# A change to a kernel

A Trainium2 kernel in Tile. Each change is traced through the code before it is run; then its result is given, and at the end why.

## The inputs

From the reference program:

~~~python
D_MODEL = 1024
BATCH = 1
SEQ = 512
DEPTH = 2
CHUNK = 64
N_MIXERS = 2
N_SB_LAYERS = (DEPTH + 1) // 2
N_RG_LAYERS = DEPTH // 2
SB_HEADS = 16
SB_HEAD_DIM = D_MODEL // SB_HEADS
Q_BLOCK = 128
RG_WIDTH = D_MODEL
RG_BLOCKS = 16
RG_BLOCK_DIM = RG_WIDTH // RG_BLOCKS
RG_CONV = 4
RG_C = 8.0
D_FF = 4 * D_MODEL
EPS = 1e-6
kernel_name = 'hybrid_stickbreak_rglru_encoder'
_drawn_inputs = setup_inputs
def setup_inputs(seed: int = 0) -> dict:
    key = jax.random.key(seed)
    ks = jax.random.split(key, 20)
    f32 = jnp.float32
    res_scale = (2.0 * DEPTH) ** -0.5
    x = jax.random.normal(ks[0], (BATCH, SEQ, D_MODEL), f32)
    norm_mix = 1.0 + 0.02 * jax.random.normal(ks[1], (DEPTH, D_MODEL), f32)
    norm_mlp = 1.0 + 0.02 * jax.random.normal(ks[2], (DEPTH, D_MODEL), f32)
    mlp_w1 = jax.random.normal(ks[3], (DEPTH, D_MODEL, D_FF), f32) * D_MODEL ** -0.5
    mlp_w2 = jax.random.normal(ks[4], (DEPTH, D_FF, D_MODEL), f32) * (D_FF ** -0.5 * res_scale)
    sb_w_qkv = jax.random.normal(ks[5], (N_SB_LAYERS, D_MODEL, 3 * D_MODEL), f32) * D_MODEL ** -0.5
    sb_w_o = jax.random.normal(ks[6], (N_SB_LAYERS, D_MODEL, D_MODEL), f32) * (D_MODEL ** -0.5 * res_scale)
    rg_w_in = jax.random.normal(ks[7], (N_RG_LAYERS, D_MODEL, 2 * RG_WIDTH), f32) * D_MODEL ** -0.5
    rg_conv_w = jax.random.normal(ks[8], (N_RG_LAYERS, RG_CONV, RG_WIDTH), f32) * RG_CONV ** -0.5
    rg_conv_b = 0.01 * jax.random.normal(ks[9], (N_RG_LAYERS, RG_WIDTH), f32)
    rg_w_a = jax.random.normal(ks[10], (N_RG_LAYERS, RG_BLOCKS, RG_BLOCK_DIM, RG_BLOCK_DIM), f32) * RG_BLOCK_DIM ** -0.5
    rg_b_a = 0.01 * jax.random.normal(ks[11], (N_RG_LAYERS, RG_WIDTH), f32)
    rg_w_x = jax.random.normal(ks[12], (N_RG_LAYERS, RG_BLOCKS, RG_BLOCK_DIM, RG_BLOCK_DIM), f32) * RG_BLOCK_DIM ** -0.5
    rg_b_x = 0.01 * jax.random.normal(ks[13], (N_RG_LAYERS, RG_WIDTH), f32)
    u = jax.random.uniform(ks[14], (N_RG_LAYERS, RG_WIDTH), f32, 0.9, 0.999)
    s = u ** (1.0 / RG_C)
    rg_lambda = jnp.log(s) - jnp.log1p(-s)
    rg_w_o = jax.random.normal(ks[15], (N_RG_LAYERS, RG_WIDTH, D_MODEL), f32) * (RG_WIDTH ** -0.5 * res_scale)
    norm_final = 1.0 + 0.02 * jax.random.normal(ks[16], (D_MODEL,), f32)
    return {'x': x, 'norm_mix': norm_mix, 'norm_mlp': norm_mlp, 'mlp_w1': mlp_w1, 'mlp_w2': mlp_w2,
            'sb_w_qkv': sb_w_qkv, 'sb_w_o': sb_w_o, 'rg_w_in': rg_w_in, 'rg_conv_w': rg_conv_w,
            'rg_conv_b': rg_conv_b, 'rg_w_a': rg_w_a, 'rg_b_a': rg_b_a, 'rg_w_x': rg_w_x,
            'rg_b_x': rg_b_x, 'rg_lambda': rg_lambda, 'rg_w_o': rg_w_o, 'norm_final': norm_final}
def setup_inputs(seed=0):
    import zlib
    import numpy as np
    out = dict(_drawn_inputs(seed))
    spreads = {}
    factors = {'norm_mix': 4.687,
     'norm_mlp': 3.514,
     'rg_conv_b': 13.136,
     'rg_b_a': 64.0,
     'rg_b_x': 51.19,
     'norm_final': 8.1}
    for name, (base, spread) in spreads.items():
        noise = np.random.default_rng([zlib.crc32(name.encode()), seed]).standard_normal(out[name].shape)
        drawn = base * np.exp(spread * noise) if base else spread * noise
        out[name] = __import__('jax').numpy.asarray(drawn.astype(out[name].dtype))
    for name, factor in factors.items():
        out[name] = (out[name] * factor).astype(out[name].dtype)
    return out
~~~

## The kernel

This version passes the check below. Parts that the changes do not touch are left out, as marked.

~~~python
from contextlib import ExitStack, nullcontext
from itertools import chain, count, islice
import numpy as np
import concourse.bass as bass
import concourse.tile as tile
from concourse import mybir
from concourse.masks import make_identity
from concourse._compat import with_exitstack
F32 = mybir.dt.float32
BF16 = mybir.dt.bfloat16
F32R = mybir.dt.float32r
AF = mybir.ActivationFunctionType
ALU = mybir.AluOpType
PSUM = bass.MemoryType.PSUM
P = 128
S = 512
D = 1024
# ... lines 18 to 20 left out
HD = 64
# ... lines 22 to 43 left out
R4 Pc4 b3 m1 T0 t3 s2 xc6 E0 E1 fz4 T1 fz6 h3 Pc5 az3 n4 d0 b4 jz3 m2 ac7 t4 E2 T2 jc7 d1 Pz2 n5 q0 d2
h4 az4 l3 W4 k0 fz5 q1 az6 G3 q2 z2 W5 X4 Pc6 b5 k1 fz7 g0 l4 g2 xz4 jz6 t5 g1 fo0 G4 s3 n6 Pz3 y1 h5 y0
# ... lines 46 to 50 left out
EARLY = 5
# ... lines 52 to 68 left out
):
    nc = tc.nc
    V, A, G, PE = nc.vector, nc.scalar, nc.gpsimd, nc.tensor
    small = ctx.enter_context(tc.tile_pool(name="small", bufs=1))
    const = ctx.enter_context(tc.tile_pool(name="const", bufs=1))
    wpool = ctx.enter_context(tc.tile_pool(name="wpool", bufs=4))
    work = ctx.enter_context(tc.tile_pool(name="work", bufs=2))
    psum = ctx.enter_context(tc.tile_pool(name="psum", bufs=2, space=PSUM))
    TAGS = ("acc", "acc", "t", "t", "o", "o")
    turn = [0]
    def bank(tag=None):
        if tag is None:
            tag = TAGS[turn[0] % len(TAGS)]
            turn[0] += 1
        return psum.tile([P, S], F32, tag=tag, name=f"ps_{tag}")
    def f(ap):
        return ap.bitcast(F32)
    colt = const.tile([P, cols.shape[1]], F32, tag="colt", name="colt")
    def col(name):
        o, n = COLS[name]
        return colt[:, o : o + n]
    dense_ones = work.tile([P, S], BF16, tag="sq", name="dense_ones")
    V.memset(dense_ones[:, :P], 1.0)
    ones = const.tile([P, P], F32, tag="ones", name="ones")
    V.memset(ones, 1.0)
    ident = const.tile([P, P], F32, tag="ident", name="ident")
    make_identity(nc, ident)
    eps_t = small.tile([P, 16], F32, tag="eps", name="eps_t")[:, :1]
    V.memset(eps_t, EPS)
    xgh = const.tile([P, C, S], F32R, tag="xgh", name="xgh")
    xgl = const.tile([P, C, S], F32R, tag="xgl", name="xgl")
    bh = const.tile([P, C, S], F32R, tag="bh", name="bh")
    bl = const.tile([P, C, S], F32R, tag="bl", name="bl")
    def halves(gname, c, xc):
        g = col(gname)[:, c : c + 1]
        A.activation(xgh[:, c, :], xc, AF.Identity, scale=g)
        return V.scalar_tensor_tensor(
            xgl[:, c, :], xc, g, f(xgh[:, c, :]), ALU.mult, ALU.subtract
        )
    def inv_rms(ps):
        r = work.tile([P, S], F32, tag="r", name="r")
        A.activation(r, ps, AF.Sqrt, bias=eps_t, scale=1.0 / D)
        V.reciprocal(r, r)
        return r
    class Squares:
        def __init__(self):
            self.begun = False
        def chunk(self, c, xc, last=None, pool=None, e=V):
            if not self.begun:
                self.begun = True
                self.acc = work.tile([P, S], F32, tag="r", name="ssq")
                A.activation(self.acc, xc, AF.Square)
            else:
                sq = (pool or work).tile([P, S], F32, tag="sq", name="sq")
                A.activation(sq, xc, AF.Square)
                with tc.issue_after(last.ins) if last else nullcontext():
                    self.last = e.tensor_tensor(self.acc, self.acc, sq, ALU.add)
        def inv_rms(self):
            ps = bank("z")
            PE.matmul(ps, ones, self.acc, start=True, stop=True)
            return inv_rms(ps)
        def inv_squares(self, ps):
            for t in range(S // P):
                PE.matmul(
                    ps[:, t : t + 1], self.acc[:, t * P : (t + 1) * P], ones[:, 0:1],
                    start=True, stop=True,
                )
            n = S // P
            rr = small.tile([P, 2 * n], F32, tag="rr", name="rr")
            V.tensor_scalar(rr[:, :n], ps[:, :n], 1.0 / D, EPS, ALU.mult, ALU.add)
            V.reciprocal(rr[:, :n], rr[:, :n])
            V.tensor_scalar(rr[:, n:], rr[:, :n], -1.0, None, ALU.mult)
            return rr
    ROOM, UP_AT, V_AT = 64, 16, 48
    def half_slab(pool, tag, at=0):
        if pool is not wpool:
            return pool.tile([P, C, P], F32R, tag=tag, name=tag)
        t = pool.tile([P, C * P + ROOM], F32R, tag=tag, name=tag)
        return t[:, at : at + C * P].rearrange("p (c f) -> p c f", c=C)
    def slab_parts(src, cuts, at=0):
        raw = wpool.tile([P, C, P], F32, tag="raw", name="raw", bufs=3)
        wh = half_slab(wpool, "wh", at)
        wl = half_slab(wpool, "wl", at)
        def fetch(i, queue=nc.sync):
            k = slice(*cuts[i : i + 2])
            queue.dma_start(out=raw[:, k, :], in_=src[:, k, :])
        def part(i, high=A.copy):
            k = slice(*cuts[i : i + 2])
            if high:
                high(wh[:, k, :], raw[:, k, :])
            if high == V.tensor_copy:
                return
            V.tensor_tensor(wl[:, k, :], raw[:, k, :], f(wh[:, k, :]), ALU.subtract)
        return wh, wl, fetch, part
    wpools, rawpools = [wpool], [wpool]
    slabs, loads = count(), count()
    behind = [None]
    def slab(src, cut=1, ks=range(C), at=0):
        raws = rawpools[next(loads) % len(rawpools)]
        raw = raws.tile([P, C, P], F32, tag="raw", name="raw", bufs=3 if raws is wpool else 1)
        k = slice(ks.start, ks.stop)
        nc.sync.dma_start(out=raw[:, k, :], in_=src[:, k, :])
        pool = wpools[next(slabs) % len(wpools)]
        wh = half_slab(pool, "wh", at)
        wl = half_slab(pool, "wl", at)
        for i in range(cut):
            k = slice(ks.start + i * len(ks) // cut, ks.start + (i + 1) * len(ks) // cut)
            A.copy(wh[:, k, :], raw[:, k, :])
            with tc.issue_after(behind[0]) if behind[0] else nullcontext():
                V.tensor_tensor(wl[:, k, :], raw[:, k, :], f(wh[:, k, :]), ALU.subtract)
        return wh, wl
    def three(ps, ah, al, wh, wl, start, stop):
        PE.matmul(ps, wh, ah, start=start, stop=False)
        PE.matmul(ps, wl, ah, start=False, stop=False)
        PE.matmul(ps, wh, al, start=False, stop=stop)
    def dense(src, ah, al, tag=None, halves=None, ks=range(C), ps=None):
        wh, wl = halves or slab(src, ks=ks)
        ps = bank(tag) if ps is None else ps
        for k in ks:
            three(ps, ah[:, k, :], al[:, k, :], wh[:, k, :], wl[:, k, :], k == ks[0], k == ks[-1])
        return ps
    def beside(ws, ah, al, pss, at, ks=range(C)):
        for i, k in enumerate(ks):
            if i in at:
                at[i]()
            for ps, (wh, wl) in zip(pss, ws):
                three(ps, ah[:, k, :], al[:, k, :], wh[:, k, :], wl[:, k, :], i == 0, i == C - 1)
    ctx.enter_context(tc.manual_schedule(engines={mybir.EngineType.PE}))
    lams = {
        n: small.tile([P, C], F32, tag=f"lam_{n}", name=n)
        for n in ("ab", "pp", "den", "s1", "s2", "pl", "c8", "c4")
    }
    c8, c4 = lams["c8"], lams["c4"]
    def softplus():
        ab, pp, den, s1, s2, pl, _, _ = lams.values()
        lam = col("lam")
        sigmoid = yield
        V.tensor_scalar(ab, lam, -1.0, None, ALU.mult)
        V.tensor_tensor(ab, ab, lam, ALU.max)
        with tc.issue_after(sigmoid.ins):
            A.activation(pp, ab, AF.Sigmoid, scale=-1.0)
        with tc.issue_after((yield).ins):
            V.tensor_scalar(den, pp, -1.0, 2.0, ALU.mult, ALU.add)
        V.reciprocal(den, den)
        V.tensor_tensor(s1, pp, den, ALU.mult)
        V.tensor_tensor(s2, s1, s1, ALU.mult)
        V.tensor_scalar(pl, s2, 1.0 / 17, 1.0 / 15, ALU.mult, ALU.add)
        for n in (13, 11, 9, 7, 5, 3, 1):
            V.tensor_tensor(pl, pl, s2, ALU.mult)
            V.tensor_scalar(pl, pl, 1.0 / n, None, ALU.add)
        V.tensor_tensor(pl, pl, s1, ALU.mult)
        V.tensor_scalar(den, lam, -1.0, 0.0, ALU.mult, ALU.max)
        V.scalar_tensor_tensor(c8, pl, 2.0, den, ALU.mult, ALU.add)
        V.tensor_scalar(c4, c8, RG_C * 0.5, None, ALU.mult)
        V.tensor_scalar(c8, c8, -RG_C, None, ALU.mult)
        yield
    soft = softplus()
    next(soft)
    NB = S // P
    PAIRS = H // 2
    half = [slice(0, HD), slice(HD, P)]
    so, early = {}, {}
    home = ctx.enter_context(tc.tile_pool(name="home", bufs=1))
    HOMES = (*(("keep", 4),) * 4, *(("w3", 3),) * 3, ("osum", 1))
    def home_tile(tag, n, name):
        return home.tile([P, S], F32, tag=tag, name=name, bufs=n)
    with ExitStack() as actx:
        hp = actx.enter_context(tc.tile_pool(name="hp", bufs=2))
        sp = actx.enter_context(tc.tile_pool(name="sp", bufs=1))
        later = sp.tile([P, S], F32, tag="later", name="later")
        G.memset(later, 0.0)
        G.affine_select(
            later[:, S - P :], later[:, S - P :], pattern=[[-1, P]], compare_op=ALU.is_gt,
            fill=1.0, base=0, channel_multiplier=1,
        )
        lasts = []
        for i in range(2):
            both = []
            for nm in ("h", "l"):
                t = sp.tile([P, 2 * P], F32R, tag=f"last{nm}{i}", name=f"last{nm}{i}")
                G.memset(f(t[:, :P]), 0.0)
                both.append(t)
            lasts.append(both)
        scans = []
        for i in range(3):
            sc = sp.tile([P, S + 1], F32, tag=f"scan{i}", name=f"scan{i}")
            G.memset(sc[:, S : S + 1], 1.0)
            scans.append(sc)
        q, kh, kl, v, w = {}, {}, {}, {}, {}
        norm = {}
        def stacked(tag, parts):
            both = []
            for j in range(2):
                t = hp.tile([P, S], F32R, tag=f"{tag}{j}", name=f"{tag}{j}")
                for a, part in zip(half, parts):
                    nc.sync.dma_start(out=f(t[a, :]), in_=f(part[half[j], :]))
                both.append(t)
            return both
        def parted(x, tag):
            xh = hp.tile([P, S], F32R, tag=f"{tag}h", name=f"{tag}h", bufs=1)
            xl = hp.tile([P, S], F32R, tag=f"{tag}l", name=f"{tag}l", bufs=1)
            A.copy(xh, x)
            V.tensor_tensor(xl, x, f(xh), ALU.subtract)
            return xh, xl
        def q_halves(pair, ps):
            q[pair] = stacked("q", parted(ps, "x"))
        def first_halves(pq, pk):
            qh, ql = parted(pq, "x")
            h = hp.tile([P, S], F32R, tag="th", name="th", bufs=3)
            l = hp.tile([P, S], F32R, tag="tl", name="tl", bufs=3)
            A.copy(h, pk)
            V.tensor_tensor(l, pk, f(h), ALU.subtract)
            q[0], kh[0], kl[0] = [], [], []
            for j in range(2):
                for tag, two, to in (("q", (qh, ql), q), ("kh", (h, h), kh), ("kl", (l, l), kl)):
                    t = hp.tile([P, S], F32R, tag=f"{tag}{j}", name=f"{tag}{j}")
                    for a, part in zip(half, two):
                        nc.sync.dma_start(out=f(t[a, :]), in_=f(part[half[j], :]))
                    to[0].append(t)
        def k_halves(pair, ps):
            ks = hp.tile([P, S], F32, tag="ks", name="ks", bufs=1)
            V.tensor_tensor(ks, ps, norm["r"], ALU.mult)
            h, l = parted(ks, "x")
            kh[pair] = stacked("kh", (h, h))
            kl[pair] = stacked("kl", (l, l))
        def xg_step(ps, k, wh, wl):
            three(ps, xgh[:, k, :], xgl[:, k, :], wh[:, k, :], wl[:, k, :], k == 0, k == C - 1)
        def qk_steps(i, pair, then, halves=None, tag="acc", ps=None, k0=0):
            if halves is None:
                with tc.issue_after(norm["copy"].ins):
                    halves = slab(w_qk[i, pair], CUT)
            wh, wl = halves
            ps = ps or bank(tag)
            for k in range(k0, C):
                xg_step(ps, k, wh, wl)
                if k == C - 1:
                    then(pair, ps)
                yield
        warm = bank("z")
        for _ in range(WARM):
            PE.matmul(warm[:, :P], dense_ones[:, :P], dense_ones[:, :P], start=True, stop=True)
        xcs = [home_tile(tag, n, "x0") for tag, n in HOMES]
        parts = [slab_parts(w_qk[i, 0], (0, 2, 4, 6, 8)) for i in range(2)]
        parts += [slab_parts(w_qk[i, 1], (0, 4, 8)) for i in range(2)]
        parts += [slab_parts(w_v[0, i], (0, 4, 8), V_AT) for i in range(2)]
        first = [bank(tag) for tag in ("acc", "acc", "t")]
        sums = hp.tile([P, S], F32, tag="early", name="ssq")
        odd = hp.tile([P, S], F32, tag="ks", name="odd", bufs=1)
        sqs = [sums, odd, *(sc[:, :S] for sc in scans)]
        sqs += [work.tile([P, S], F32, tag=tag, name="sq") for tag in ("sq", "sq", "r")]
        others = {getattr(mybir.EngineType, e) for e in ("Activation", "DVE", "Pool", "SP")}
        with tc.manual_schedule(engines=others):
            A.dma_start(out=colt, in_=cols)
            parts[1][2](0, A)
            A.activation(small.tile([P, 1], F32, tag="rt", name="early", bufs=2), eps_t, AF.Sqrt)
            for c in range(C):
                nc.sync.dma_start(out=xcs[c], in_=xT[:, c, :])
                if c in (0, 2, 4, 6):
                    for j in range(2 if c else 1):
                        parts[j][2](c // 2)
                if c in (1, 7):
                    parts[2][2](c // 7)
            for j in range(3, 6):
                for i in range(2):
                    parts[j][2](i)
            def first_products():
                units = [(0, k) for k in range(C)]
                for k, at in enumerate((2, 3, 5, 7)[:AHEAD]):
                    units.insert(at, (2, k))
                for j, k in units:
                    for n, (low, y) in enumerate(((0, xgh), (0, xgl), (1, xgh))):
                        for i in ((0, 1) if j == 0 else (j,)):
                            PE.matmul(
                                first[i], parts[i][low][:, k, :], y[:, k, :], start=k == n == 0,
                                stop=k == C - 1 and n == 2,
                            )
                first_halves(*first[:2])
            parts[0][3](0, V.tensor_copy)
            for kind, c in START:
                if kind == "p":
                    first_products()
                elif kind == "x":
                    halves("mix0", c, xcs[c])
                elif (kind, c) == ("q", 0):
                    parts[0][3](c, None)
                elif kind != "s":
                    parts["qknm".index(kind)][3](c)
                else:
                    A.activation(sqs[c], xcs[c], AF.Square)
                    if c:
                        V.tensor_tensor(sums, sums, sqs[c], ALU.add)
        def inverse():
            pc = bank("z")
            for t in range(NB):
                PE.matmul(
                    pc[:, t : t + 1], sums[:, t * P : (t + 1) * P], ones[:, 0:1],
                    start=True, stop=True,
                )
            rc, rp, rn = (small.tile([P, NB], F32, tag=n, name=n) for n in ("rc", "rp", "rn"))
            diag = work.tile([P, S], F32, tag="sq", name="diag")
            with tc.high_priority():
                norm["root"] = A.activation(rc, pc[:, :NB], AF.Sqrt, bias=eps_t, scale=1.0 / D)
                V.reciprocal(rc, rc)
                with tc.issue_after(norm["root"].ins):
                    A.activation(
                        small.tile([P, 1], F32, tag="rt", name="early", bufs=2), eps_t, AF.Sigmoid
                    )
                for t in range(NB):
                    ts = slice(t * P, (t + 1) * P)
                    V.tensor_scalar(diag[:, ts], ident, rc[:, t : t + 1], None, ALU.mult)
                V.tensor_scalar(rp, rc, SCALE, None, ALU.mult)
                V.tensor_scalar(rn, rc, -SCALE, None, ALU.mult)
            norm.update(rc=rc, rp=rp, rn=rn)
            yield
            pr = bank("z")
            PE.matmul(pr, ones, diag, start=True, stop=True)
            r = work.tile([P, S], F32, tag="r", name="r")
            with tc.high_priority():
                norm["copy"] = A.copy(r, pr)
            norm["r"] = r
            yield
        def v_steps(m, tags=("acc",) * NB):
            if m:
                ws = [slab(w_v[m, i], CUT, at=V_AT) for i in range(2)]
            else:
                ws = [u[:2] for u in parts[4:]]
                for u, name in zip(parts[4:], ("root", "copy")):
                    with tc.issue_after(norm[name].ins):
                        for i in range(2):
                            u[3](i)
            ws = [[t.rearrange("p (k two) f -> p k (two f)", two=2) for t in u] for u in ws]
            for t in range(NB):
                ts = slice(t * P, (t + 1) * P)
                ps = bank(tags[t])[:, : 2 * P]
                for k in range(C):
                    wh, wl = (u[:, k % 4, :] for u in ws[k // 4])
                    PE.matmul(ps, xgh[:, k, ts], wh, start=k == 0, stop=False)
                    PE.matmul(ps, xgh[:, k, ts], wl, start=False, stop=False)
                    PE.matmul(ps, xgl[:, k, ts], wh, start=False, stop=k == C - 1)
                    if k == C - 1:
                        vt = hp.tile([P, 4, P], F32R, tag=f"v{t}", name=f"v{t}")
                        pv = ps.rearrange("p (h d) -> p h d", h=4)
                        rc = norm["rc"][:, t : t + 1]
                        A.activation(vt[:, :, :HD], pv, AF.Identity, scale=rc)
                        V.scalar_tensor_tensor(
                            vt[:, :, HD:], pv, rc, f(vt[:, :, :HD]), ALU.mult, ALU.subtract
                        )
                        v[m, t] = vt
                    if k % 2:
                        yield
        def so_part(c):
            wh, wl = slab(w_so[c], ks=range(EARLY))
            ps = bank("acc")
            for k in range(EARLY):
                three(ps, bh[:, k, :], bl[:, k, :], wh[:, k, :], wl[:, k, :], k == 0, k == EARLY - 1)
                if k == EARLY - 1:
                    early[c] = hp.tile([P, S], F32, tag="early", name="early")
                    A.copy(early[c], ps)
                yield
        def so_steps(c, tag):
            wh, wl = slab(w_so[c], CUT)
            ps = bank(tag)
            so[c] = ps, wh, wl
            for k in range(C - 2):
                three(ps, bh[:, k, :], bl[:, k, :], wh[:, k, :], wl[:, k, :], k == 0, False)
                yield
        def so_more(c, k):
            ps, wh, wl = so[c]
            three(ps, bh[:, k, :], bl[:, k, :], wh[:, k, :], wl[:, k, :], False, k == C - 1)
            yield
        def so_late(c, tag, k0):
            ps = bank(tag)
            so[c] = ps, *late[c]
            for k in range(k0, C - 1):
                wh, wl = late[c]
                three(ps, bh[:, k, :], bl[:, k, :], wh[:, k, :], wl[:, k, :], k == k0, False)
                yield
        class Spread:
            def __init__(self, tiles, k0):
                self.tiles = [t.rearrange("p (k f) -> p k f", f=P) for t in tiles]
                self.k0 = k0
            def __getitem__(self, at):
                k = at[1] - self.k0
                return self.tiles[k // 4][:, k % 4, :]
        def late_slab(c, k0, tags):
            raw = wpool.tile([P, C, P], F32, tag="raw", name="raw", bufs=3)
            nc.sync.dma_start(out=raw[:, k0:, :], in_=w_so[c][:, k0:, :])
            n = (C - k0 + 3) // 4
            tiles = [hp.tile([P, S], F32R, tag=t, name=t) for t in tags]
            for i in range(n):
                a, b = k0 + 4 * i, min(k0 + 4 * i + 4, C)
                h, l = (t[:, : (b - a) * P].rearrange("p (k f) -> p k f", f=P) for t in tiles[i::n])
                A.copy(h, raw[:, a:b, :])
                V.tensor_tensor(l, raw[:, a:b, :], f(h), ALU.subtract)
            late[c] = Spread(tiles[:n], k0), Spread(tiles[n:], k0)
        late, marks = {}, {}
        turns = [0]
        def score_steps(pair):
            for j in range(2):
                for qb in range(NB):
                    n = (qb + 1) * P
                    nn = max(n, 2 * P)
                    lhsT = q[pair][j][:, qb * P : n]
                    z = bank("z")
                    PE.matmul(z[:, :nn], lhsT, kh[pair][j][:, :nn], start=True, stop=False)
                    PE.matmul(z[:, :nn], lhsT, kl[pair][j][:, :nn], start=False, stop=True)
                    keep = home_tile("keep", 4, "keep")
                    pool = home if qb == NB - 1 else hp
                    wt = pool.tile([P, n], F32, tag=f"w{qb}", name=f"w{qb}", bufs=3)
                    if pair == 0:
                        V.tensor_tensor(keep[:, :n], z[:, :n], norm["r"][:, :n], ALU.mult)
                        z = keep
                    A.activation(wt, z[:, :n], AF.Sigmoid, scale=norm["rp"][:, qb : qb + 1])
                    marks["keep"] = A.activation(
                        keep[:, :n], z[:, :n], AF.Sigmoid, scale=norm["rn"][:, qb : qb + 1]
                    )
                    t = wt[:, qb * P : n]
                    G.affine_select(
                        t, t, pattern=[[-1, P]], compare_op=ALU.is_gt,
                        fill=0.0, base=0, channel_multiplier=1,
                    )
                    sc = scans[turns[0] % 3]
                    turns[0] += 1
                    V.tensor_tensor_scan(
                        sc[:, S - n : S][:, ::-1], keep[:, :n][:, ::-1], later[:, S - n :][:, ::-1],
                        1.0, ALU.mult, ALU.max,
                    )
                    G.tensor_tensor(wt, wt, sc[:, S - n + 1 : S + 1], ALU.mult)
                    w[pair, j, qb] = wt
                    yield
        lows = []
        def low():
            pair, o = lows.pop()
            V.tensor_tensor(bl[:, pair, :], o, f(bh[:, pair, :]), ALU.subtract)
        def value_steps(pair):
            po, ready, left = {}, {}, {}
            o = None
            def turn(j, kb):
                n = S - kb * P
                tr = bank("t")
                for qb in range(kb, NB):
                    PE.transpose(
                        tr[:, (qb - kb) * P : (qb - kb + 1) * P],
                        w[pair, j, qb][:, kb * P : (kb + 1) * P], ident,
                    )
                if kb < NB - 1:
                    th = hp.tile([P, S], F32R, tag="th", name="th", bufs=3)
                    tl = hp.tile([P, S], F32R, tag="tl", name="tl", bufs=3)
                    dh, dl, q0 = th[:, :n], tl[:, :n], kb * P
                    ready[j, kb] = dh, dl, q0
                else:
                    mh, ml = lasts[j]
                    dh, dl, q0 = mh[:, P:], ml[:, P:], (kb - 1) * P
                    ready[j, kb] = mh, ml, q0
                with tc.high_priority():
                    A.copy(dh, tr[:, :n])
                    left[j, kb] = V.tensor_tensor(dl, tr[:, :n], f(dh), ALU.subtract)
            def times(j, kb):
                nonlocal o
                if o is None:
                    o = home_tile("osum", 1, "osum")
                if kb == 0:
                    po[j] = bank("o")
                mh, ml, q0 = ready[j, kb]
                vt = v[pair // 2, kb][:, pair % 2 * 2 + j, :]
                PE.matmul(po[j][:, q0:], vt, mh, start=kb == 0, stop=False)
                PE.matmul(po[j][:, q0:], vt, ml, start=False, stop=kb == NB - 1)
                if kb == NB - 1:
                    tmp = hp.tile([HD, S], F32, tag="otmp", name="otmp", bufs=1)
                    A.copy(tmp, po[j][HD:, :])
                    V.tensor_tensor(o[half[j], :], po[j][:HD, :], tmp, ALU.add)
            order = [(j, kb) for j in range(2) for kb in range(NB)]
            for i, g in enumerate(order):
                turn(*g)
                yield
                if i == 1:
                    yield
                if i == 2 and lows:
                    with tc.issue_after(left[order[1]].ins):
                        low()
                if i > 1:
                    times(*order[i - 2])
                    yield
            for g in order[-2:]:
                times(*g)
                yield
            A.copy(bh[:, pair, :], o)
            lows.append((pair, o))
            if pair == PAIRS - 1:
                low()
            yield
        fill = []
        held_halves = []
        def hold_halves(*which):
            held_halves.append(which)
        def qk(pair):
            if pair == 1:
                return [
                    (qk_steps(0, pair, hold_halves, parts[2][:2], ps=first[2], k0=AHEAD), C - AHEAD),
                    (qk_steps(1, pair, k_halves, parts[3][:2], "o"), C),
                ]
            return [(qk_steps(1, pair, k_halves), C), (qk_steps(0, pair, q_halves), C)]
        for p in range(1, PAIRS):
            if p > 1 and p % 2 == 0:
                values = v_steps(p // 2)
            fill += qk(p)
            if p == 1:
                fill += [(v_steps(0, ("acc", "acc", "t", "o")), 2 * C)]
            else:
                fill += [(islice(values, C), C)]
        fill += [(so_part(c), EARLY) for c in (4, 5)]
        fill += [(so_steps(c, "acc"), C - 2) for c in (0, 1)]
        fill += [(so_steps(c, "z"), C - 2) for c in (2, 3)]
        fill += [(so_more(c, C - 2), 1) for c in range(4)]
        LATE = AHEAD + sum(n for _, n in fill)
        fill += [(so_late(4, "t", EARLY), 2), (so_late(5, "t", EARLY), 2), (so_late(6, "o", 0), C - 1)]
        chains = []
        for p in range(PAIRS):
            less = LESS * (p == PAIRS - 1)
            chains += [
                [score_steps(p), 8, SCORE0 + PACE * p + LATER * (p == 0), SCORES - less - LATER * (p == 0)],
                [value_steps(p), 18, VAL0 + PACE * p + HOLD * (p == 0), VALS - less],
            ]
        inv = inverse()
        steps = chain(*(g for g, _ in fill))
        n_fill = AHEAD + sum(n for _, n in fill)
        due = sorted(
            (start + i * span / n, x, i)
            for x, (gen, n, start, span) in enumerate(chains) for i in range(n)
        )
        done = 0
        for i in range(AHEAD, n_fill):
            if i == LATE - 14:
                late_slab(4, EARLY, ("kh0", "kl0"))
                late_slab(5, EARLY, ("kh1", "kl1"))
            if i == LATE - 8:
                late_slab(6, 0, ("q0", "q1", "kh0", "kh1"))
            if i == LATE:
                x = [home_tile(tag, n, "x") for tag, n in HOMES[:7]]
                for c in range(7):
                    nc.sync.dma_start(out=x[c], in_=xT[:, c, :])
                for c in early:
                    G.tensor_tensor(x[c], x[c], early[c], ALU.add)
            next(steps)
            if i in (SUMS, BROAD):
                next(inv)
            if i == BROAD:
                with tc.issue_after(norm["copy"].ins):
                    q_halves(*held_halves.pop())
            if i == LATE // 2:
                soft.send(marks["keep"])
            while done < len(due) and due[done][0] < i + 1:
                next(chains[due[done][1]][0])
                done += 1
        for _, x, _ in due[done:]:
            next(chains[x][0])
        for gen in (steps, *(c[0] for c in chains)):
            assert next(gen, None) is None
        for c in range(C - 1):
            for _ in so_more(c, C - 1):
                pass
            if c == 0:
                so_next = {C - 1: slab(w_so[C - 1], CUT)}
        x.append(home_tile(*HOMES[7], "x"))
        nc.sync.dma_start(out=x[7], in_=xT[:, 7, :])
    def add_x(c, ps):
        V.tensor_tensor(x[c], x[c], ps, ALU.add)
    def residual(srcs, gname, begun={}, ready={}):
        for c in range(C):
            add_x(c, begun[c][0] if c in begun else dense(srcs[c], bh, bl, halves=ready.get(c)))
            halves(gname, c, x[c])
    residual(w_so, "mlp0", so, so_next)
    NQ = DFF // D
    HS = S // 2
    BLOCKS = 7
    class Ordered:
        def __init__(self, e):
            self.e, self.on, self.prev = e, False, None
        def __getattr__(self, name):
            def do(*args, **kwargs):
                with tc.issue_after(self.prev.ins) if self.prev else nullcontext():
                    ins = getattr(self.e, name)(*args, **kwargs)
                if self.on:
                    self.prev = ins
                return ins
            return do
        def turn(self, on):
            self.on, self.prev = on, None
    class Mlp:
        PRODUCTS = {
            "P1": (0, "b11", None, "X", 0, False),
            "P5": (5, "b11", "b12", "V", 3, False),
            "P6": (3, "b11", "b22", "X", 1, True),
            "P3": (4, "b22", None, "V", 1, False),
            "P7": (6, "b12", "b22", "X", 3, True),
            "P2": (1, "b21", None, "W", 0, False),
            "P4": (2, "b11", "b21", "X", 2, False),
        }
        SOURCES = {"b11": (0, 0), "b12": (0, 1), "b21": (1, 0), "b22": (1, 1)}
        BANKS = "oottaazz"
        def __init__(self, ctx, layer):
            self.layer, self.sq, self.first = layer, Squares(), None
            self.V, self.A = Ordered(V), Ordered(A)
            self.mp = ctx.enter_context(tc.tile_pool(name=f"mlp{layer}", bufs=2))
            self.c = [
                self.mp.tile([P, 2, S], F32, tag=f"c{i}", name=f"c{i}", bufs=1) for i in range(4)
            ]
            self.begun, self.a = set(), {}
            self.turns = count()
            self.blocks = ExitStack()
            self.bp = self.blocks.enter_context(tc.tile_pool(name=f"blocks{layer}", bufs=2))
            self.u, self.lows, self.s3, self.slots = {}, {}, [], None
            self.s41 = self.bp.tile([P, C // 2, S], F32R, tag="s41", name="s41", bufs=1)
        def y(self, t, h):
            return self.c[t // 2 * 2 + h][:, t % 2, :]
        def bank(self):
            tag = self.BANKS[next(self.turns) % 8]
            return bank("acc" if tag == "a" else tag)
        def u_tile(self, p):
            if p:
# ... lines 689 to 723 left out
        def split(self, p, i, of, to):
            h, l = (t[:, i, to, :] for t in self.places(p))
# ... lines 726 to 731 left out
        def sums(self, p, i, of=slice(4)):
# ... lines 733 to 735 left out
        def xa(self, block, k):
            lo, hi = slice(0, HS), slice(HS, S)
# ... lines 738 to 748 left out
        def sums_of_x(self, k):
            lo, hi = slice(0, HS), slice(HS, S)
# ... lines 751 to 771 left out
        def halves_of_sums(self, k):
            lo, hi = slice(0, HS), slice(HS, S)
            u, v = x[k], x[C // 2 + k]
            if k % 2 == 0:
                self.s3.append(work.tile([P, S], F32R, tag="r", name="s3"))
# ... lines 777 to 796 left out
        def split_slot(self, p, t, to):
            h, l = (a[:, :, to, :] for a in self.places(p))
# ... lines 799 to 863 left out
                t = wpool.tile([P, C, P], F32, tag="raw", name="raw", bufs=3)
# ... lines 865 to 868 left out
        def added(self, unit, name, far=False):
            _, b, to, *_ = self.PRODUCTS[name]
            if far or name in self.FAR:
                G.dma_start(
                    out=unit[b].rearrange("p j n -> p (j n)"), in_=unit["src"](to), accum_op=ALU.add
                )
            elif to:
                self.V.tensor_tensor(unit[b], unit[b], unit[to], ALU.add)
        FAR = "P7", "P4"
        def times(self, name, g, i, w, ps, new, cols=slice(0, S)):
            block = self.PRODUCTS[name][0]
            ts = slice(i * P, (i + 1) * P)
# ... lines 881 to 889 left out
        def collect(self, name, i, ps, cols=slice(0, S)):
# ... lines 891 to 903 left out
        def order(self, kind):
            order = self.ORDERS[kind].split()
            return [(name, int(g)) for name, g in zip(order[::2], order[1::2])]
        def part(self, sums, name, g, w):
            to = self.PRODUCTS[name][3]
            if to not in sums:
                sums[to] = [self.bank() for _ in range(2)]
# ... lines 911 to 916 left out
            for n, pairs in enumerate(rounds):
                for i in range(2):
                    for j in range(2):
                        for a, y in pairs:
                            PE.matmul(
                                sums[to][i], a[:, j, block, i * P : (i + 1) * P], y[:, j, :],
# ... lines 923 to 928 left out
        def run(self, first, between, end):
# ... lines 930 to 981 left out
            def last_sums(u, which):
                for to, a, b, how in which:
                    self.V.tensor_tensor(u[to], u[a], u[b], how)
# ... lines 985 to 1004 left out
            def prepare_or_hold(i, then=None):
                if i + 1 < len(steps) and steps[i + 1][0] == "up" and steps[i + 1][3] == "P1":
                    held.append(i + 4)
                else:
                    prepare(i + 4, then)
            def leave(i):
# ... lines 1011 to 1034 left out
                if held:
                    prepare(held.pop())
                    if p:
                        self.sums(0, slice(0, 2), slice(1, 4))
# ... lines 1039 to 1054 left out
                if op:
# ... lines 1056 to 1060 left out
                    if p and name == "P3":
                        later.append(rest)
                    else:
                        rest()
                    if name == "P2" and not p:
                        self.split(p, slice(0, 2), slice(0, 3), slice(0, 3))
# ... lines 1067 to 1071 left out
                elif name == "P4":
                    self.sums(p, slice(0, 2), slice(1))
                elif name in ("P5", "P6") and p:
                    n = ("P5", "P6").index(name)
                    self.split(0, n, slice(0, 4), slice(3, 7))
# ... lines 1077 to 1084 left out
            self.split(1, 1, slice(0, 3), slice(0, 3))
# ... lines 1086 to 1089 left out
            self.split(1, 1, slice(0, 4), slice(3, 7))
            between(C - 1)
            for i, (kind, q4, g, name) in enumerate(steps):
# ... lines 1093 to 1096 left out
                if kind == "down":
                    self.part(sums.setdefault((kind, q4, 0), {}), name, g, ws.pop(i))
# ... lines 1099 to 1102 left out
                to = self.PRODUCTS[name][3]
                new = to not in banks
                if new:
                    banks[to] = self.bank()
                self.up(name, ws.pop(i), banks[to], new)
# ... lines 1108 to 1110 left out
        def quarters(self, between, end):
            for c in range(C - 1):
                self.squared(c)
                p, i = c // 4, c % 4 // 2
                if c % 2:
                    self.split(p, i, slice(0, 3), slice(0, 3))
                    self.sums(p, i)
                    self.split(p, i, slice(0, 4), slice(3, 7))
# ... lines 1119 to 1134 left out
    with ExitStack() as mctx:
# ... lines 1136 to 1181 left out
        with tc.tile_pool(name="squares", bufs=4) as pool:
# ... lines 1183 to 1186 left out
    with ExitStack() as rctx:
# ... lines 1188 to 1202 left out
        def gate_blocks(c):
            for j in range(2):
                a = slice(j * HD, (j + 1) * HD)
# ... lines 1206 to 1218 left out
        def fetch(key):
            i = int(key[1:]) + (C if key[0] == "c" else 0)
            pool = wmore if next(fetched) % 4 == 3 else wpool
            raws[key] = pool.tile([P, C, P], F32, tag="raw", name="raw", bufs=3 if pool is wpool else 1)
            nc.sync.dma_start(out=raws[key], in_=w_ro[i] if key[0] == "o" else w_in[i])
# ... lines 1224 to 1279 left out
        def gates(c):
# ... lines 1281 to 1283 left out
            for i in range(2):
# ... lines 1285 to 1288 left out
                pg[c].append(pi)
        def sigmoids(c):
            for t, p, b in zip((aa, om), pg.pop(c), ("b_a", "b_x")):
# ... lines 1292 to 1320 left out
        STEPS = {
            "f": fetch, "a": weights_high, "x": weights_low, "j": weights_added, "P": product,
# ... lines 1323 to 1343 left out
    with ExitStack() as mctx:
# ... lines 1345 to 1360 left out
        def factors():
            for h in range(2):
                gb.append(home_tile(*HOMES[h], "gb"))
# ... lines 1364 to 1370 left out
        def square(t, h, i, cols=slice(0, S), end=False):
# ... lines 1372 to 1380 left out
        def scaled(t, h, cols=slice(0, S), behind=None):
# ... lines 1382 to 1391 left out
        def store(t, h, cols=slice(0, S), queue=nc.sync):
            queue.dma_start(
# ... lines 1394 to 1396 left out
        def both(t, h, rt, cols=slice(0, S), last=None, queue=nc.sync):
# ... lines 1398 to 1400 left out
            store(t, h, cols, queue)
            return done
        def one(t, h, rt, last=None, queue=nc.sync):
# ... lines 1404 to 1406 left out
            store(t, h, queue=queue)
        def end(ws, xs):
            EG.turn(True)
            for t in range(2):
# ... lines 1411 to 1415 left out
                both(t, 1, rt, last=mlp.gained)
# ... lines 1417 to 1426 left out
            two = root(2, 1)
            parts = [slice(i * HS, (i + 1) * HS) for i in range(2)]
            for i, cols in enumerate(parts):
# ... lines 1430 to 1435 left out
                if i == 0:
                    scaled_two = both(2, 0, two)
                    one(2, 1, two, last=sq)
                    scaled(3, 1, behind=mlp.y(2, 0))
            rt = root(3, 2)
            both(3, 0, rt)
            one(3, 1, rt, queue=nc.scalar)
# ... lines 1443 to 1458 left out
def kernel(**inputs):
# ... lines 1460 to 1492 left out
    args = [
        nc.dram_tensor(f"in_{k}", a.shape, mybir.dt.from_np(a.dtype), kind="ExternalInput").ap()
        for k, a in arrays.items()
    ]
    args.append(nc.dram_tensor("out_0", (S, D), F32, kind="ExternalOutput").ap())
# ... lines 1498 to 1501 left out
~~~

## The check

Each version is built for the chip and then run in the instruction-level simulator with its race detector on. The run must end, and the outputs must be finite and agree with the reference within bounds. A version can fail by a data race, a semaphore race, a deadlock, NaN or inf, wrong values, a read of memory that it has not written, or a refusal by the build. The simulator fills memory that was never written with NaN and refuses most reads of bytes that still belong to an earlier tile. Tile gives a tile its slot at its first write; tiles of one tag take their slots in the order in which the code first writes them, while other ready work may be reordered; a deadlock over slots is found when the kernel is built.

## Change 1, to the kernel above

~~~diff
--- before.py
+++ after.py
@@ -257,13 +257,10 @@
         q, kh, kl, v, w = {}, {}, {}, {}, {}
         norm = {}
         def stacked(tag, parts):
-            both = []
-            for j in range(2):
-                t = hp.tile([P, S], F32R, tag=f"{tag}{j}", name=f"{tag}{j}")
-                for a, part in zip(half, parts):
-                    nc.sync.dma_start(out=f(t[a, :]), in_=f(part[half[j], :]))
-                both.append(t)
-            return both
+            t = hp.tile([P, 2, S], F32R, tag=tag, name=tag)
+            for a, part in zip(half, parts):
+                nc.sync.dma_start(out=f(t[a, :, :]), in_=f(part).rearrange("(j p) s -> p j s", j=2))
+            return [t[:, j, :] for j in range(2)]
         def parted(x, tag):
             xh = hp.tile([P, S], F32R, tag=f"{tag}h", name=f"{tag}h", bufs=1)
             xl = hp.tile([P, S], F32R, tag=f"{tag}l", name=f"{tag}l", bufs=1)
@@ -278,13 +275,8 @@
             l = hp.tile([P, S], F32R, tag="tl", name="tl", bufs=3)
             A.copy(h, pk)
             V.tensor_tensor(l, pk, f(h), ALU.subtract)
-            q[0], kh[0], kl[0] = [], [], []
-            for j in range(2):
-                for tag, two, to in (("q", (qh, ql), q), ("kh", (h, h), kh), ("kl", (l, l), kl)):
-                    t = hp.tile([P, S], F32R, tag=f"{tag}{j}", name=f"{tag}{j}")
-                    for a, part in zip(half, two):
-                        nc.sync.dma_start(out=f(t[a, :]), in_=f(part[half[j], :]))
-                    to[0].append(t)
+            for tag, two, to in (("q", (qh, ql), q), ("kh", (h, h), kh), ("kl", (l, l), kl)):
+                to[0] = stacked(tag, two)
         def k_halves(pair, ps):
             ks = hp.tile([P, S], F32, tag="ks", name="ks", bufs=1)
             V.tensor_tensor(ks, ps, norm["r"], ALU.mult)
@@ -450,11 +442,11 @@
             def __getitem__(self, at):
                 k = at[1] - self.k0
                 return self.tiles[k // 4][:, k % 4, :]
-        def late_slab(c, k0, tags):
+        def late_slab(c, k0, *tags):
             raw = wpool.tile([P, C, P], F32, tag="raw", name="raw", bufs=3)
             nc.sync.dma_start(out=raw[:, k0:, :], in_=w_so[c][:, k0:, :])
             n = (C - k0 + 3) // 4
-            tiles = [hp.tile([P, S], F32R, tag=t, name=t) for t in tags]
+            tiles = [hp.tile([P, 2, S], F32R, tag=t, name=t)[:, j, :] for t in tags for j in range(2)]
             for i in range(n):
                 a, b = k0 + 4 * i, min(k0 + 4 * i + 4, C)
                 h, l = (t[:, : (b - a) * P].rearrange("p (k f) -> p k f", f=P) for t in tiles[i::n])
@@ -599,10 +591,10 @@
         done = 0
         for i in range(AHEAD, n_fill):
             if i == LATE - 14:
-                late_slab(4, EARLY, ("kh0", "kl0"))
-                late_slab(5, EARLY, ("kh1", "kl1"))
+                late_slab(4, EARLY, "kh")
+                late_slab(5, EARLY, "kl")
             if i == LATE - 8:
-                late_slab(6, 0, ("q0", "q1", "kh0", "kh1"))
+                late_slab(6, 0, "q", "kh")
             if i == LATE:
                 x = [home_tile(tag, n, "x") for tag, n in HOMES[:7]]
                 for c in range(7):
~~~

### Trace

1. The hunks in order.
 - `stacked`: the tags `{tag}0` and `{tag}1` of [128, 512] F32R give way to one tag `q`, `kh` or `kl` of [128, 2, 512]. Four DMAs on `nc.sync` become two. The source is the whole `part`, rearranged `"(j p) s -> p j s"`. Views `t[:, j, :]` are returned.
 - `first_halves`: its own interleaved loop over `j` is replaced by three calls of `stacked`.
 - `late_slab`: takes `*tags` and takes each of its tiles as one half of a two-half tile.
 - Calls: `"kh"`; `"kl"`; then `"q", "kh"`.

2. Space in `hp`, with `bufs=2`. Before, six tags of 512 × 4 = 2048 bytes with 2 slots took 24576 bytes per partition. After, three tags of 4096 bytes with 2 slots take 24576 bytes. There is no growth, so no space total is needed.

3. The destination of the new DMA. `t[a, :, :]` with `half[0] = slice(0, 64)` is 64 partitions × 2 × 512, and each partition row is contiguous. For `half[1]` it is partitions 64 to 127. Together the two DMAs write all 128 × 1024 elements, so every byte later read as `q[pair][j]` is named by a write. The destination partition comes from dim 0 alone, which is legal.

4. The source of the new DMA. `part` is `xh`, `xl`, `h` or `l`, an SBUF tile of [128, 512]; `f(part)` has the pattern [[512, 128], [1, 512]] in steps and counts. The rearrange `"(j p) s -> p j s", j=2` splits the partition axis with `j` outer and `p` = 64 inner. The result is [[512, 64], [64·512 = 32768, 2], [1, 512]]. Dim 0 steps one row; dim 1 steps 64 whole rows, which is 64 partitions in flat indexing.
 The old code never did this: `part[half[j], :]` carried the partition start in the address, and each pattern had a single partition dim.

5. Does a DMA accept a later dim that steps partitions on its SBUF side? The Trainium skill's DMA page answers in its rules for kernel authors: the partition is taken from dim 0 only, and a later step is applied inside that partition's own row, so an SBUF tensor viewed as `(k p) f -> p k f` is mis-addressed. The source in step 4 is that view with other letters. No shape register walks it, and it is a source, so the exemption named there for a destination does not cover it.
 Run by hand for pair 0, tag `q`, `a` = 0:64, `part` = `qh`. For `p` = 0, `j` = 0 the read is partition 0, bytes 0 to 2047 of the tile, as intended. For `p` = 0, `j` = 1 the intent is partition 64. By the rule the read is partition 0 at the tile's start plus 32768 × 4 = 131072 bytes. For `p` = 63, `j` = 1 the intent is partition 127, and the read is partition 63, 128 KiB on. Every `j` = 1 half of `q`, `kh` and `kl`, for all eight pairs, is sourced outside `part`.

6. What lies there? The tile is 2048 bytes long in its partition, so 131072 bytes on is another tile, an unwritten stretch or beyond the usable range. The printed pools do not fix the addresses. The SBUF page of the Trainium skill states the same dim 0 rule for compute operands, where the back end refuses an illegal step of dim 0; the DMA page reports that the back end lets through forms of this kind that are not plain transposes. So two ends are open: a check on the operand in the builder, or a run that reads foreign bytes. If flat indexing were used instead, the values would be exactly the intended ones. The fault stands as an operand that breaks a hardware rule.

7. `first_halves` ordering. The old order interleaved `q0 kh0 kl0 q1 kh1 kl1`; now it is `q`, `kh`, `kl`. `q[0]`, `kh[0]` and `kl[0]` are assigned as lists of two views before `score_steps(0)` indexes `q[pair][j][:, qb * P : n]`. The name `stacked` is defined above all its users. This closes at `to[0] = stacked(tag, two)`.

8. `late_slab` shapes. With `k0` = EARLY = 5, `n` = (8 − 5 + 3) // 4 = 1; `"kh"` yields two views, `tiles[:1]` for the high part and `tiles[1:]` for the low. Each holds 3 × 128 = 384 of 512 columns. With `k0` = 0, `n` = 11 // 4 = 2; `"q", "kh"` yields four views: high parts in both `q` halves, low parts in both `kh` halves. `tiles[i::n]` gives (q0, kh0) and (q1, kh1), as before. `t.rearrange` on a [128, 512] view is legal for the contiguous free axis.

9. Slots. First writes of `kh`: pairs 0 to 7, then slab 4, then slab 6, ten in all; `kl` has nine and `q` nine. With two slots, slab 4's `kh` follows pair 6 and slab 6's `kh` follows pair 7. Before, `kh0` for slab 6 waited only for pair 7's `j` = 0 scores; now the whole tile waits for `j` = 1 too.
 Can PE reach `so_late(6)` at `k` = 0 before the last pair 7 score matmul? PE is in manual order, and that would be a cycle. `so_late(6)` comes after four steps of `so_late(4)` and `so_late(5)` from `LATE`, and slab 6 is prepared at `LATE - 8`. The constants `SCORE0`, `PACE` and `SCORES` are left out, so the exact position is not derivable. The old code already needed pair 7's `j` = 1 scores before `k` = 4, so the margin shrinks by at most four steps.

10. Race view of the merged tiles. Matmuls on `t[:, 0, :]` now share a tile with the `j` = 1 half, but both DMAs write both halves before either is read, and Tile orders reads behind the tile's writers. Nothing else in the changed lines drops a wait.

11. Weighing. The one fault that does not depend on hidden constants is the source pattern of step 4, in the first `stacked` call of `first_halves` and in every later one. It is met when the DMA is built, ahead of any slot cycle. The likeliest form is a refusal of the operand for stepping partitions in a later dim. Next comes a run in which the `j` = 1 half is read from foreign or unwritten bytes. A pass remains possible only where the view is taken flat. The slot tightening of step 9 ranks last. The forecast is a refusal at build.

Verdict before the run: the build refuses it (chance of passing: 30 in 100).

### Result

The version deadlocked.

~~~text
DeadlockException: Deadlock detected!
Tile raw_3117 (needed by I-3118, InstDMACopy from kernel.py::170) is waiting for a slot of tag 'raw' (without tag= or offset=, a tile's tag is its name) of pool 'wpool' (bufs=3); all of that tag's slots are held by raw_2876, raw_3016, raw_3111.
Tile kh_2880 (needed by I-2883, InstTensorTensor from kernel.py::454) is waiting for a slot of tag 'kh' (without tag= or offset=, a tile's tag is its name) of pool 'hp' (bufs=2); all of that tag's slots are held by kh_2806, kh_2807.
Tile wh_3018 (needed by I-3020, InstTensorCopy from kernel.py::176) is waiting for a slot of tag 'wh' (without tag= or offset=, a tile's tag is its name) of pool 'wpool' (bufs=4); all of that tag's slots are held by wh_2668, wh_2750, wh_2791, wh_2854.
If the tiles on a line above must be live at the same time, raise bufs= for their tag or give some of them another tag.
  line 1490, in kernel: with _tile.TileContext(nc, schedule_with_timeline_sim=True) as tc:
~~~

## Trying a fix

The `kh` line names the cycle. In `late_slab`, `hp.tile(...)` stands inside `for t in tags for j in range(2)`, so it is called once per `j`. Slab 4 thus owns `kh_2806` and `kh_2807`, both slots, each half used. Slab 6 then needs `kh_2880` for its low part. Slab 4 is last read by `so_more(4, C - 1)`, after `so_late(6)` in PE's manual order, and `so_late(6)` needs `kh_2880`. The `raw` and `wh` lines are other waits at the same stop. Steps 8 and 9 counted one tile per tag, which the repair here makes true; more `bufs` would feed the waste. The source pattern found in steps 4 and 5 is a separate fault: it must name its partitions through dim 0, which takes one DMA per half of the merged tile.

~~~diff
--- before.py
+++ after.py
@@ -260,5 +260,6 @@
             t = hp.tile([P, 2, S], F32R, tag=tag, name=tag)
             for a, part in zip(half, parts):
-                nc.sync.dma_start(out=f(t[a, :, :]), in_=f(part).rearrange("(j p) s -> p j s", j=2))
+                for j in range(2):
+                    nc.sync.dma_start(out=f(t[a, j, :]), in_=f(part[half[j], :]))
             return [t[:, j, :] for j in range(2)]
         def parted(x, tag):
@@ -447,5 +448,6 @@
             nc.sync.dma_start(out=raw[:, k0:, :], in_=w_so[c][:, k0:, :])
             n = (C - k0 + 3) // 4
-            tiles = [hp.tile([P, 2, S], F32R, tag=t, name=t)[:, j, :] for t in tags for j in range(2)]
+            tiles = [hp.tile([P, 2, S], F32R, tag=t, name=t) for t in tags]
+            tiles = [t[:, j, :] for t in tiles for j in range(2)]
             for i in range(n):
                 a, b = k0 + 4 * i, min(k0 + 4 * i + 4, C)
~~~

Slab 4 now takes one `kh` slot after pair 6, and slab 6 the other after pair 7. Pair 7 must already have let go when `kh_2807` got its slot, before `so_late(4)` could run, so its scores do not wait on the late matmuls. Space stays 24576 bytes. The four DMAs of `stacked` read plain partition ranges and cover both halves. What remains is a new order of releases elsewhere, a small risk. Chance of passing: 89 in 100.

The patched version passed the check.

The run confirms that the two edits together pass; the patched version was not run on a chip. One tile per tag cures the slot cycle. The edit in `stacked` was never run alone, so the pass does not prove it necessary for the check; it rests on the DMA page's dim 0 rule. It gives up the halved DMA count, four per call again, while the merged tiles and the shared helper stay. `first_halves` is mended through `stacked`.

## Why change 1 failed

The deciding rule is that a slot stays held until the tile's last reader is done; it comes from the message and the code. Before the change, `kh0` and `kh1` were separate tags of two slots and `late_slab` called `hp.tile` once per tag. Slab 4 took one slot of `kh0` and slab 6 the other; `kh1` likewise served slabs 5 and 6, so slab 6 never waited for slab 4.

On a chip. The build stops while the instructions are being ordered, so no program exists and nothing reaches a chip.

The trace in hindsight. Step 8 went wrong at "high parts in both `q` halves, low parts in both `kh` halves". Its counts of two and four views are right, but it took `for j in range(2)` as indexing one tile, while each view belongs to a tile of its own. So its "as before" does not hold for the slots. Step 9 inherits it: "ten in all", nine and nine should be 12 first writes of `kh` and 10 each of `kl` and `q`, and slab 6's `kh` follows slab 4, not pair 7. It then asked only about pair 7's scores and never followed slab 4's last reader, though `range(k0, C - 1)` and the closing `so_more(c, C - 1)` are printed.

Step 9's closing estimate, that "the margin shrinks by at most four steps", falls with that count: slab 6 cannot get its `kh` slots at any margin. Step 11 ranked an operand refusal ahead of any slot cycle, and called the source pattern "the one fault that does not depend on hidden constants"; the slot cycle does not depend on them either, since the order of slab 4, slab 6 and the closing `so_more` is printed. Tracing got past that DMA, and ordering stopped first. The partition-stepping source of steps 4 and 5 breaks the DMA page's dim 0 rule; whether a later check would catch it is not shown by any run. The patched version lacks it, since it reads `part[half[j], :]` again.

To carry over. When separate tags are merged into one tile used in halves, count how often the allocating call runs, inside a comprehension or a loop. Then follow each slot to its tile's last reader in the order of the engine that reads it.
